# A change to a kernel

A Trainium2 kernel in raw Bass. Each change is traced through the code before it is run; then its result is given, and at the end why.

## The inputs

From the reference program:

~~~python
D_MODEL = 1024
BATCH = 1
SEQ = 1024
DEPTH = 1
DEC_BATCH = 8
DEC_SEQ = 4
PAST_LEN = 8192
PAGE_SIZE = 128
GLA_HEADS = 4
GLA_DK = D_MODEL // 8
GLA_DV = D_MODEL // 4
GLA_KW = GLA_HEADS * GLA_DK
GLA_VW = GLA_HEADS * GLA_DV
GLA_GATE_RANK = 16
GLA_GATE_TAU = 16.0
GLA_CHUNK = 64
GLA_NORM_EPS = 1e-5
RW_HEAD = 64
RW_HEADS = D_MODEL // RW_HEAD
RW_W = RW_HEADS * RW_HEAD
RW_DECAY_RANK = 64
RW_A_RANK = 64
RW_GATE_RANK = 128
RW_SHIFT_W = 3 * RW_W + RW_DECAY_RANK + RW_A_RANK + RW_GATE_RANK
RW_GN_EPS = 64e-5
O_GQ = 0
O_GK = O_GQ + GLA_KW
O_GV = O_GK + GLA_KW
O_GG = O_GV + GLA_VW
O_GA = O_GG + GLA_VW
O_RW = O_GA + GLA_GATE_RANK
O_MG = O_RW + RW_SHIFT_W
PROJ_W = O_MG + 2 * D_MODEL
R_R = 0
R_K = RW_W
R_V = 2 * RW_W
R_WL = 3 * RW_W
R_AL = R_WL + RW_DECAY_RANK
R_GL = R_AL + RW_A_RANK
PEER_HEADS = 8
PEER_NKEYS = 128
PEER_N = PEER_NKEYS * PEER_NKEYS
PEER_QHALF = 128
PEER_TOPK = 16
PEER_BLOCK = 128
NORM_EPS = 1e-6
kernel_name = 'hybrid_gla_rwkv7_peer_step'
~~~

The reference program's inputs, by name, type and shape:

~~~text
x_prompt: float32 [1, 1024, 1024]
x_sample: float32 [8, 4, 1024]
c_prompt: float32 [1, 1024]
c_sample: float32 [8, 1024]
state_gla: float32 [1, 8, 4, 128, 256]
state_rwkv: float32 [1, 8, 16, 64, 64]
state_shift: float32 [1, 8, 3328]
w_ada: float32 [1, 1024, 6144]
b_ada: float32 [1, 6144]
g_pre_mix: float32 [1, 1024]
g_post_mix: float32 [1, 1024]
g_pre_ffn: float32 [1, 1024]
g_post_ffn: float32 [1, 1024]
w_in: float32 [1, 1024, 8464]
w_gla_gate: float32 [1, 16, 512]
b_gla_gate: float32 [1, 512]
g_gla_norm: float32 [1, 1024]
mu_shift: float32 [1, 3328]
rw_w0: float32 [1, 1024]
rw_w2: float32 [1, 64, 1024]
rw_a0: float32 [1, 1024]
rw_a2: float32 [1, 64, 1024]
rw_g2: float32 [1, 128, 1024]
rw_k_k: float32 [1, 1024]
rw_k_a: float32 [1, 1024]
rw_r_k: float32 [1, 16, 64]
rw_gn_w: float32 [1, 1024]
rw_gn_b: float32 [1, 1024]
w_b_gla: float32 [1, 1024, 1024]
w_b_rw: float32 [1, 1024, 1024]
w_out: float32 [1, 1024, 1024]
peer_wq: float32 [1, 1024, 2048]
peer_keys: float32 [1, 8, 2, 128, 128]
peer_u: float32 [1, 16384, 1024]
peer_v: float32 [1, 16384, 1024]
~~~

## The kernel

This version passes the check below. Parts that the changes do not touch are left out, as marked.

~~~python
from contextlib import ExitStack
import numpy as np
import concourse.bass as bass
from concourse import mybir
F32 = mybir.dt.float32
U32 = mybir.dt.uint32
F32R = mybir.dt.float32r
ALU = mybir.AluOpType
ACT = mybir.ActivationFunctionType
AX = mybir.AxisListType
P = 128
D = 1024
KD = D // P
SEQ = 1024
NB, NT = 8, 4
NS = NB * NT
M = SEQ + NS
NSEQ = 1 + NB
G3 = M // 3
TILES = SEQ // P
# ... lines 21 to 23 left out
def split(eng, hi, lo, x, masked, link):
    link(eng.tensor_scalar(masked.bitcast(U32), x.bitcast(U32), HIGH_BITS, None, ALU.bitwise_and))
    eng.tensor_copy(hi, masked)
    link(eng.tensor_tensor(lo, x, masked, ALU.subtract))
# ... lines 28 to 38 left out
    def sem(self, name):
        return self.nc.alloc_semaphore(name=f"{self.name}_{name}")
class Chain:
    def __init__(self, eng, sem):
        self.eng, self.sem, self.base, self.n = eng, sem, 0, 0
    def link(self, ins):
        self.n += 1
        ins.then_inc(self.sem, 1)
        self.eng.wait_ge(self.sem, self.base + self.n)
# ... lines 48 to 54 left out
        self.before, self.per = self.n, per
# ... lines 56 to 59 left out
def modulation(nc, t, xT, modT):
    CG = 12
    LAG = CG - (TILES + 1)
    with ExitStack() as ctx:
# ... lines 64 to 67 left out
        bias = s.sb("bias", [1, 6 * D])
# ... lines 69 to 74 left out
        sq = s.sb("sq", [P, D])
        ssq = s.sb("ssq", [P, TILES + 1])
        eps = s.sb("eps", [P, 1])
# ... lines 78 to 84 left out
        cleared, x_ready, turned = s.sem("cleared"), s.sem("x_ready"), s.sem("x_turned")
# ... lines 86 to 91 left out
        own, own_act = s.sem("vector_chain"), s.sem("scalar_chain")
        def cols(i):
            return slice(i * P, i * P + P) if i < TILES else slice(SEQ, M)
        with nc.Block() as block:
            @block.sync
            def _(sp):
                sp.dma_start(cT[:, :], t["cT"]).then_inc(small_in, 16)
                sp.dma_start(bias[:, :], t["b_ada"]).then_inc(small_in, 16)
                for n in range(4):
                    sp.dma_start(gains[:, n, :], t["gains"][n:n + 1, :].broadcast_to([NSEQ, D])).then_inc(small_in, 16)
# ... lines 102 to 113 left out
            def _(act):
                ch = Chain(act, own_act)
                act.wait_ge(small_in, 96)
                act.activation(sg[:, :], cT[:, :], ACT.Exp, scale=-1.0).then_inc(expd, 1)
                act.wait_ge(x_in, 48)
                act.wait_ge(cleared, 2)
# ... lines 120 to 124 left out
                for g in range(CG):
                    i = g - LAG
                    if i + 1 >= 0 and i + 1 <= TILES:
                        v, r = (x[:, i + 1, :], ssq[:, i + 1:i + 2]) if i + 1 < TILES else (xs[:, :], ssq[0:NS, TILES:TILES + 1])
                        act.activation(v, v, ACT.Copy, scale=r).then_inc(x_ready, 1)
# ... lines 130 to 140 left out
            def _(dve):
                ch = Chain(dve, own)
                dve.memset(eps[:, :], NORM_EPS).then_inc(cleared, 1)
                dve.memset(ssq[:, :], 1.0).then_inc(cleared, 1)
# ... lines 145 to 196 left out
def load_mod(eng, t, dst, row, samples, sem):
    if not samples:
        eng.dma_start(dst[:, :], t["mod"][0:1, row, :].broadcast_to([P, D])).then_inc(sem, 16)
        return
    for b in range(NB):
        eng.dma_start(dst[b * NT:(b + 1) * NT, :],
                      t["mod"][1 + b:2 + b, row, :].broadcast_to([NT, D])).then_inc(sem, 16)
def projection(nc, t, xT, modT):
# ... lines 205 to 208 left out
    with ExitStack() as ctx:
# ... lines 210 to 217 left out
        og = s.sb("og", [16, M])
# ... lines 219 to 227 left out
        own = s.sem("vector_chain")
        with nc.Block() as block:
            @block.sync
            def _(sp):
# ... lines 232 to 247 left out
                sp.dma_start(t["gaT"], og[:, :]).then_inc(stored[0], 16)
# ... lines 249 to 251 left out
            def _(act):
                for g in range(3):
                    c0, c1 = g * G3, min((g + 1) * G3, SEQ)
                    for k in range(KD):
                        last = act.activation(xT[:, k, c0:c1], xT[:, k, c0:c1], ACT.Identity,
                                              scale=modT[:, 0, k, 0:1], bias=modT[:, 1, k, 0:1])
                    last.then_inc(shifted, 1)
                def evacuate(i, first):
                    for n in range(W):
# ... lines 261 to 263 left out
                        act.copy(o[:, n, 0:G3], acc[n][:, 0, 0:G3]).then_inc(first_out, 1)
# ... lines 265 to 268 left out
                act.copy(og[:, 0:G3], acc[0][0:16, 0, 0:G3]).then_inc(first_out, 1)
            @block.vector
            def _(dve):
# ... lines 272 to 276 left out
                def split_w(i, n):
                    dve.wait_ge(w_in[n], i * 16 + 16)
                    split(dve, w2[0][:, n, :, :], w2[1][:, n, :, :], w[:, n, :, :], masked[:, :, 0:P], ch.link)
                    dve.sem_inc(w_split, 1)
                split_w(0, 0)
                for g in range(3):
                    dve.wait_ge(shifted, g + 1)
                    tokens = slice(g * G3, (g + 1) * G3)
                    split(dve, *(part[:, :, tokens] for part in hT), xT[:, :, tokens], masked[:, :, :], ch.link)
                    dve.sem_inc(hT_ready, 1)
                split_w(0, 1)
                dve.wait_ge(wg_in, 16)
                split(dve, wg2[0][:, :, :], wg2[1][:, :, :], wg[:, :, :], masked[:, :, 0:16], ch.link)
                def evacuate(i, first, more):
                    for n in range(W):
# ... lines 292 to 296 left out
                        dve.tensor_copy(o[:, n, G3:M].rearrange("p (g c) -> p g c", g=2),
                                        acc[n][:, 1:3, 0:G3]).then_inc(rest_out, 1)
# ... lines 299 to 305 left out
                dve.tensor_copy(og[:, G3:M].rearrange("p (g c) -> p g c", g=2),
                                acc[0][0:16, 1:3, 0:G3]).then_inc(rest_out, 1)
            @block.tensor
            def _(pe):
                def project(n, wn, m, first=False):
                    for g in range(3):
                        if first:
                            pe.wait_ge(hT_ready, g + 1)
                        for k in range(KD):
                            last = matmul3(pe, acc[n][0:m, g, 0:G3], [part[:, k, :] for part in wn],
                                           [part[:, k, g * G3:(g + 1) * G3] for part in hT],
# ... lines 317 to 331 left out
def front(nc, t):
    with ExitStack() as ctx:
        s = Stage(nc, ctx, "front")
        xT = s.sb("xT", [P, KD, M])
        modT = s.sb("modT", [P, 2, KD, NSEQ])
        with nc.cleanup_on_exit():
            modulation(nc, t, xT, modT)
# ... lines 339 to 363 stand in the diff
    with ExitStack() as ctx:
        s = Stage(nc, ctx, "gla")
        ident = s.sb("ident", [P, P])
        mask = s.sb("mask", [P, P])
        mask_s = s.sb("mask_s", [NS, NS])
        seq_rows = s.sb("seq_rows", [NS, NB])
        starts = s.sb("starts", [P, M])
        gaT = s.sb("gaT", [16, M])
        wz = s.sb("wz", [16, GH, P])
        cst = s.sb("cst", [P, GH, 3])
        qk = s.sb("qk", [P, 2, M])
        vg = [s.sb(f"vg{n}", [P, 4, M]) for n in range(2)]
        S_in = s.sb("S_in", [P, NB, GV])
        S_out = s.sb("S_out", [P, NB, GV])
        z = s.sb("z", [P, M])
        sp_ = s.sb("softplus", [P, M])
        B = s.sb("B", [P, M])
        up, dn, rest = s.sb("exp_up", [P, M]), s.sb("exp_down", [P, M]), s.sb("exp_rest", [P, M])
        ends = s.sb("ends", [P, 2, SEQ // GC + NB])
        qe, ke, k2 = ([s.sb(f"{name}{n}", [P, M]) for n in range(2)] for name in ("qe", "ke", "k2"))
# ... lines 384 to 386 left out
        at = s.sb("at", [P, 2, P])
        o = [s.sb(f"o{n}", [P, 2, M]) for n in range(2)]
        og = s.sb("og", [P, 2, M])
        sq, sig, rstd = s.sb("sq", [P, 2, M]), s.sb("sig", [P, 2, M]), s.sb("rstd", [P, M])
        ones = s.sb("ones", [P, P])
        eps = s.sb("eps", [P, 1])
# ... lines 393 to 404 stand in the diff
        for step in STEPS:
            count[step[0]] = count.get(step[0], 0) + 1
            number[step] = count[step[0]]
        tiles = [step[1:] for step in STEPS if step[0] == "turn"]
        assert tiles == [step[1:] for step in STEPS if step[0] == "o"]
        zb_users = [step for step in STEPS if step[0] in ("z", "ms")]
        states = [(h, 2 * x + n if kind == "st" else CH + x) for kind, h, x in STEPS if kind in ("st", "ss")
                  for n in range(2 if kind == "st" else 1)]
        def upto(kind, h, x=0):
            return number[kind, h, x]
        def state_at(h, j):
            return states.index((h, j)) + 1
        def last_state(h, i):
            return state_at(h, 2 * i + 1 if i < TILES else CH + NB - 1)
# ... lines 419 to 425 left out
        g_cols = lambda g: slice(g * G3, (g + 1) * G3)
        with nc.Block() as block:
            @block.sync
            def _(sp):
                def load_qk(h):
                    for n in range(2):
                        sp.dma_start(qk[:, n, :], t["pT"][h + n * GH]).then_inc(qk_in, 16)
                def load_vg(h):
                    for n in range(2):
                        sp.dma_start(vg[h % 2][:, n, :], t["pT"][h * 2 + (2 * GH + n)]).then_inc(vg_in[h % 2], 16)
                        sp.dma_start(vg[h % 2][:, 2 + n, :], t["pT"][h * 2 + (4 * GH + n)]).then_inc(vg_in[h % 2], 16)
                def load_states(h):
# ... lines 438 to 463 stand in the diff
                        sp.wait_ge(scaled, 3 * (h + 2))
# ... lines 465 to 501 stand in the diff
                        n = upto("turn", h, x) - 1
                        rows = P if x < TILES else NS
                        act.wait_ge(turned, n + 1)
                        before = kv_before(h, x)
                        if before:
                            act.wait_ge(o_summed, upto("o", *before))
                            act.wait_ge(s_summed, last_state(*before))
                        act.copy(turned_kv(h, x)[0:rows, :], tb[0:rows, n % 2, 0:3 * P]).then_inc(kv_ready, 1)
                    elif kind == "o":
                        n = upto("o", h, x) - 1
# ... lines 512 to 541 stand in the diff
                    dve.wait_ge(ends_ready, h + 1)
                    kvs = s_b[:, n % 2, 0:GV]
                    if j >= CH:
                        b = j - CH
                        if b == 0:
                            dve.wait_ge(states_in, 32 * (h + 1))
                            if h:
                                dve.wait_ge(s_stored, 16 * h)
                        dve.scalar_tensor_tensor(out=S_out[:, b, :], in0=S_in[:, b, :], scalar=ends[:, h % 2, j:j + 1],
                                                 in1=kvs, op0=ALU.mult, op1=ALU.add).then_inc(S_ready, 1)
                        return
                    if j >= 4:
                        dve.wait_ge(o_summed, upto("o", h, (j - 3) // 2))
                    elif j == 3:
                        if h:
                            dve.wait_ge(p_stored, 16 * h)
                    elif h:
                        dve.wait_ge(o_summed, upto("o", h - 1, TILES - 1))
                    if j:
                        dve.wait_ge(S_ready, state_at(h, j - 1))
                        dve.scalar_tensor_tensor(out=S[:, (j + 1) % 4, :], in0=S[:, j % 4, :], scalar=ends[:, h % 2, j:j + 1],
                                                 in1=kvs, op0=ALU.mult, op1=ALU.add).then_inc(S_ready, 1)
                    else:
                        dve.tensor_copy(S[:, 1, :], kvs).then_inc(S_ready, 1)
                for kind, h, x in STEPS:
                    if kind == "z":
                        dve.wait_ge(z_summed, 3 * h + x + 1)
                        if h:
                            dve.wait_ge(softplus_ready, h)
                        dve.tensor_scalar(z[:, g_cols(x)], zb[:, 0:G3], cst[:, h, 0:1], None,
                                          ALU.add).then_inc(z_read, 1)
                    elif kind == "sums":
                        dve.wait_ge(softplus_ready, h + 1)
# ... lines 575 to 581 stand in the diff
                            Bc = B[:, c0:c1].rearrange("p (j c) -> p j c", c=c)
                            last = dve.tensor_tensor(rest[:, c0:c1].rearrange("p (j c) -> p j c", c=c),
# ... lines 584 to 602 stand in the diff
                                          ALU.mult).then_inc(at_ready, 1)
                    elif kind == "st":
                        state(h, 2 * x)
                        state(h, 2 * x + 1)
                    elif kind == "ks":
                        n = upto("turn", h, TILES) - 1
                        dve.wait_ge(kv_ready, n + 1)
                        if h:
                            dve.wait_ge(s_summed, last_state(h - 1, TILES))
                        dve.tensor_tensor(k2s[:, :, :], kv_s[:, 0:P].unsqueeze(1).broadcast_to([NS, NB, P]),
                                          seq_rows[:, :].unsqueeze(2).broadcast_to([NS, NB, P]),
# ... lines 614 to 635 stand in the diff
                    if n:
                        kind, h, x = zb_users[n - 1]
                        pe.wait_ge(z_read if kind == "z" else ms_read, 3 * h + x + 1)
                def state(h, j, lhsT, rhs):
                    n = state_at(h, j) - 1
                    if n >= 2:
                        pe.wait_ge(S_ready, n - 1)
                    pe.matmul(s_b[:, n % 2, 0:GV], lhsT, rhs, start=True, stop=True).then_inc(s_summed, 1)
                for step in STEPS:
                    kind, h, x = step
                    if kind == "z":
# ... lines 647 to 653 stand in the diff
                        last.then_inc(ms_summed, 1)
                    elif kind == "turn":
                        n = upto("turn", h, x) - 1
# ... lines 657 to 662 stand in the diff
                            last = pe.transpose(tb[0:rows, n % 2, m * P:(m + 1) * P], src[:, c0:c0 + rows], ident[:, :])
                        last.then_inc(turned, 1)
                        if n:
                            pe.wait_ge(at_ready, n)
                        pe.matmul(at_b[0:rows, 0:rows], ke[h % 2][:, c0:c0 + rows], qe[h % 2][:, c0:c0 + rows],
                                  start=True, stop=True).then_inc(at_summed, 1)
                    elif kind == "st":
                        n = upto("turn", h, x) - 1
# ... lines 671 to 674 left out
                    elif kind == "ss":
                        n = upto("turn", h, TILES) - 1
                        pe.wait_ge(kv_ready, n + 1)
                        pe.wait_ge(k2s_ready, h + 1)
                        state(h, CH + x, k2s[:, x, :], kv_s[:, P:3 * P])
                    elif kind == "o":
                        n = upto("o", h, x) - 1
# ... lines 682 to 684 left out
                        if n >= 2:
                            pe.wait_ge(o_ready, n - 1)
# ... lines 687 to 689 left out
                        if x < TILES:
                            for j in (2 * x, 2 * x + 1):
                                if j:
                                    pe.wait_ge(S_ready, state_at(h, j - 1))
                                    for m in range(2):
                                        c = m * rows + (j % 2) * GC
                                        last = pe.matmul(o_b[:, n % 2, c:c + GC], S[:, j % 4, m * P:(m + 1) * P],
                                                         qe[h % 2][:, j * GC:(j + 1) * GC], start=False, stop=True,
                                                         skip_group_check=True)
                        else:
                            pe.wait_ge(states_in, 32 * (h + 1))
                            for b in range(NB):
                                for m in range(2):
                                    c = m * rows + b * NT
                                    last = pe.matmul(o_b[:, n % 2, c:c + NT], S_in[:, b, m * P:(m + 1) * P],
                                                     qe[h % 2][:, c0 + b * NT:c0 + (b + 1) * NT], start=False, stop=True,
                                                     skip_group_check=True)
                        last.then_inc(o_summed, 1)
RC, RH = 64, 64
PAIRS = 8
RW0 = 24
CHUNKS = SEQ // RC + 1
MW = CHUNKS * RC
QUADS = ((0, 4), (4, 4), (8, 4), (12, 4), (16, 1))
LEVELS = 5
DECAY = -float(np.exp(-0.5))
def rw_levels(q):
# ... lines 717 to 722 stand in the diff
        return [("turn", *quads[i], r) for r in range(3)] if i < len(quads) else []
    def gen(i):
        return [(kind, *quads[i], None) for kind in ("gen", "g0", "g1", "g2")] if i < len(quads) else []
    def inverse(i):
        if i >= len(quads):
            return []
        q = quads[i][1]
        return [(kind, *quads[i], (l, d)) for l in range(rw_levels(q)) for kind in "PT" for d in range(rw_duos(q))]
    def chunks(i):
        c0, n = QUADS[quads[i][1]]
        return [(kind, *quads[i], c) for c in range(c0, c0 + n) for kind in "XUS"]
    def some(j, *names):
        return [(name, j, 0, None) for name in names] if 0 <= j < PAIRS else []
    def expand(j, *parts):
        return [("expand", j, part, None) for part in parts] if j < PAIRS else []
    def others(j, q, i):
        t, g = turn(i + 1), gen(i + 2)
        if q == 0:
            return ((expand(j, 4) if j else []) + some(j - 1, "mean", "sq") + some(j + 1, "lerp0") + t + some(j - 1, "var")
                    + g + some(j + 1, "mix0") + some(j - 1, "scale", "gate") + some(j, "bonus"))
        if q == 1:
            return (some(j + 1, "w") + t + some(j + 1, "lerp1", "a", "mix1") + g
                    + some(j + 1, "lerp2", "mix2", "kk", "scan"))
        if q == 2:
            return some(j + 1, "km") + t + some(j + 1, "norm") + g + some(j + 1, "exps", "kkn") + expand(j + 1, 0)
        if q == 3:
            return t + expand(j + 1, 1) + g + expand(j + 1, 2)
# ... lines 750 to 759 stand in the diff
    with ExitStack() as ctx:
        s = Stage(nc, ctx, "rw")
        ident = s.sb("ident", [P, RH])
        strict = s.sb("strict", [P, 2, RC])
        incl = s.sb("incl", [P, 2, RC])
        first_l = s.sb("first_l", [P, RC])
        first_u = s.sb("first_u", [P, RC])
        join = s.sb("join", [P, LEVELS, RC])
# ... lines 768 to 771 left out
        cst = s.sb("cst", [P, PAIRS, 10])
        keep_k = s.sb("keep_k", [P, PAIRS])
# ... lines 774 to 786 left out
        ends = s.sb("ends", [P, 2, SEQ // RC + NB])
# ... lines 788 to 810 left out
        eps = s.sb("eps", [P, 2])
        zb = s.ps("zb", [P, 3, 512])
# ... lines 813 to 816 left out
        NAMES = ("consts_in first_in rest_in g2_in states_in cleared idents_ready sho_ready lerped mixed sg_ready av_ready "
                 "kk_ready squares ss_ready rn_ready L_ready km_ready exps_ready ends_ready kkn_ready scaled "
# ... lines 819 to 823 left out
        sem = {n: s.sem(n) for n in NAMES}
        (consts_in, first_in, rest_in, g2_in, states_in, cleared, idents_ready, sho_ready, lerped, mixed, sg_ready, av_ready,
# ... lines 826 to 830 left out
         shift_stored, out_stored, stored, own, own_act, wa_ready) = (sem[n] for n in NAMES)
# ... lines 832 to 840 left out
        def at(kind, j, q=0, detail=None):
# ... lines 842 to 844 left out
        def sums(kind, j):
# ... lines 846 to 858 left out
        with nc.Block() as block:
            @block.sync
            def _(sp):
                for dst, name in ((ident, "rw_ident"), (strict, "rw_strict"), (incl, "rw_incl"), (first_l, "rw_first_l"),
# ... lines 863 to 868 left out
                    if len(src.shape) == 3:
                        sp.dma_start(dst[:, :, :], src).then_inc(consts_in, 16)
                    else:
                        sp.dma_start(dst[:, :], src).then_inc(consts_in, 16)
                for n in range(2):
                    sp.dma_start(raw[n], t["pT"][RW0 + 24 + n]).then_inc(consts_in, 16)
# ... lines 875 to 877 left out
                sp.wait_ge(cleared, CLEARED)
                def load_first(j):
                    sp.dma_start(raw[0], t["pT"][j + RW0]).then_inc(first_in, 16)
                    sp.dma_start(sh[:, :, :], t["rw_sh"][j]).then_inc(first_in, 16)
                    sp.dma_start(w2a2[:, :], t["w2a2"][j]).then_inc(first_in, 16)
# ... lines 883 to 887 left out
                def load_states(j):
                    for n in range(2):
                        sp.dma_start(S_in[HALVES[n], :, :], t["state_rwkv"][j][n]).then_inc(states_in, 16)
# ... lines 891 to 899 left out
                sp.wait_ge(w_summed, sums("a", 0))
                load_first(1)
                for j in range(PAIRS):
                    if j + 1 < PAIRS:
                        sp.wait_ge(scaled, at("expand", j, NQ - 1))
                        sp.wait_ge(ends_ready, j + 1)
# ... lines 906 to 912 left out
                    if j + 2 < PAIRS:
                        sp.wait_ge(mixed, at("mix2", j + 1))
                        sp.wait_ge(w_summed, sums("a", j + 1))
                        load_first(j + 2)
                    sp.wait_ge(S_ready, (j + 1) * (C - 1))
# ... lines 918 to 925 left out
                sp.wait_ge(out_ready, PAIRS)
                sp.dma_start(t["orT"][PAIRS - 1], d[:, :]).then_inc(out_stored, 16)
                sp.wait_ge(shift_stored, 16 * (PAIRS + 1))
                sp.wait_ge(stored, 64 * PAIRS)
                sp.wait_ge(out_stored, 16 * PAIRS)
            def samples(ap):
                return ap[:, SEQ:M].rearrange("p (b c) -> p b c", c=NT)
            @block.scalar
            def _(act):
                ch = Chain(act, own_act)
                act.wait_ge(consts_in, 16 * CONSTS)
# ... lines 937 to 942 left out
                for kind, j, q, x in STEPS:
                    n = QUADS[q][1]
                    if kind == "lerp0":
                        act.wait_ge(first_in, (j + 1) * 48)
# ... lines 947 to 953 left out
                    elif kind == "w":
                        act.wait_ge(w_summed, sums("w", j))
                        if j:
                            act.wait_ge(scaled, at("expand", j - 1, NQ - 1))
                        act.activation(g3(sg[:, 0:M]), zb[:, :, 0:G3], ACT.Sigmoid, bias=cst[:, j, 3:4]).then_inc(sg_ready, 1)
                    elif kind == "a":
                        act.wait_ge(w_summed, sums("a", j))
                        act.activation(g3(av[:, 0:M]), zb[:, :, 0:G3], ACT.Sigmoid, bias=cst[:, j, 4:5]).then_inc(av_ready, 1)
                    elif kind == "kk":
# ... lines 963 to 965 left out
                        act.activation(rn[:, :], kk[:, 0:M], ACT.Square).then_inc(squares, 1)
                    elif kind == "norm":
                        act.wait_ge(ss_ready, j + 1)
                        ch.link(act.activation(rn[:, :], rn[:, :], ACT.Ln, scale=2.0 ** 32))
                        act.activation(rn[:, :], rn[:, :], ACT.Exp, scale=-0.5, bias=eps[:, 1:2]).then_inc(rn_ready, 1)
                    elif kind == "exps":
# ... lines 972 to 974 left out
                        act.activation(Lp[:, :], Lp[:, :], ACT.Exp, scale=DECAY).then_inc(exps_ready, 1)
                    elif kind == "kkn":
                        act.wait_ge(exps_ready, j + 1)
# ... lines 978 to 980 left out
                        act.copy(ends[:, j % 2, C - 1:C - 1 + NB], Ei[:, SEQ + NT - 1:M:NT]).then_inc(ends_ready, 1)
                    elif kind == "expand":
                        c0, m, cols = part_cols(q)
                        act.wait_ge(mixed, at("mix2", j))
                        if j:
                            act.wait_ge(o_summed, last_chunk(j - 1, q))
                        act.copy(vE[:, cols], V[:, cols]).then_inc(v_kept, 1)
                    elif kind == "turn":
                        act.wait_ge(turned, at("turn", j, q, x))
                        act.copy(nat[x][q][:, 0:n, :], zb[:, x, 0:n * RC].rearrange("p (i s) -> p i s", i=n)).then_inc(nat_ready, 1)
# ... lines 991 to 995 left out
                    elif kind == "X":
                        act.wait_ge(x_summed, at("X", j, q, x))
                        act.copy(Xs[:, :], x_b).then_inc(x_ready, 1)
                        if 0 < x < C - 1:
                            act.wait_ge(ends_ready, j + 1)
                            act.wait_ge(S_ready, j * (C - 1) + x)
                            act.activation(Su[:, :], S[:, x % 2, :], ACT.Copy, scale=ends[:, j % 2, x:x + 1]).then_inc(Su_ready, 1)
                    elif kind == "S" and (x % 8 == 7 or x == C - 1):
                        act.wait_ge(o_summed, at("S", j, q, x))
# ... lines 1005 to 1007 left out
                        act.copy(oT[:, first * RC:(x + 1) * RC], o_b[:, (3 * j + x // 8) % 2, 0:(x + 1 - first) * RC]).then_inc(o_ready, 1)
                    elif kind == "sq":
# ... lines 1010 to 1012 left out
                        act.activation(rn[:, :], d[:, :], ACT.Square).then_inc(d_squared, 1)
                    elif kind == "var":
                        act.wait_ge(w_summed, sums("var", j))
                        ch.link(act.activation(g3(rn[:, :]), zb[:, :, 0:G3], ACT.Ln, bias=eps[:, 0:1]))
                        act.activation(rn[:, :], rn[:, :], ACT.Exp, scale=-0.5).then_inc(rstd_ready, 1)
            @block.vector
            def _(dve):
                ch = Chain(dve, own)
                for buf in (R[:, M:MW], K[:, M:MW], V[:, M:MW], sg[:, M:MW], kk[:, M:MW], av[:, M:MW], a_seq[:, :]):
                    dve.memset(buf, 0.0).then_inc(cleared, 1)
                dve.memset(eps[:, 0:1], 64e-5).then_inc(cleared, 1)
                dve.memset(eps[:, 1:2], 16.0 * float(np.log(2.0))).then_inc(cleared, 1)
                dve.wait_ge(consts_in, 16 * CONSTS)
                dve.tensor_copy(T0[:, :, :, :, :].rearrange("p d a c s -> p (d a c) s"),
                                ident[:, :].unsqueeze(1).broadcast_to([P, 8, RC])).then_inc(cleared, 1)
                dve.wait_ge(cleared, CLEARED)
# ... lines 1029 to 1041 left out
                dve.sem_inc(wa_ready, 1)
                for kind, j, q, x in STEPS:
                    n = QUADS[q][1]
                    smp = q == NQ - 1
                    if kind[:4] == "lerp":
                        m = int(kind[4])
                        if m == 0:
                            dve.wait_ge(first_in, (j + 1) * 48)
# ... lines 1050 to 1205 left out
            def _(pe):
# ... lines 1207 to 1221 left out
                for step in STEPS:
# ... lines 1223 to 1325 left out
                    elif kind == "S":
# ... lines 1327 to 1334 left out
                        turn = 3 * j + x // 8
# ... lines 1336 to 1363 left out
def merge(nc, t):
    with ExitStack() as ctx:
# ... lines 1366 to 1441 left out
        with ExitStack() as ctx2:
# ... lines 1443 to 1447 left out
            sq = free[:, 11 * D:12 * D]
            ss = s.sb("ss", [P, 2])
            eps = s.sb("eps", [P, 1])
            (cleared, turned, y_summed, rstd1, rstd2, x2_ready, h2_ready, y_read, oc, oa) = (
                s.sem(n) for n in ("cleared", "mt_ready", "y_summed", "rstd1", "rstd2", "x2_ready",
                                   "h2_ready", "y_read", "vector_chain", "scalar_chain"))
# ... lines 1454 to 1557 left out
DENSE = 4
ND = DENSE * P
UNITS = (TILES - DENSE) * HEADS
# ... lines 1561 to 1565 left out
class OldRouter:
# ... lines 1567 to 1593 left out
    def sums(self, dve, ch):
# ... lines 1595 to 1612 left out
    def exps(self, act):
# ... lines 1614 to 1617 left out
class Router:
# ... lines 1619 to 1682 left out
    def exps(self, act):
# ... lines 1684 to 1687 left out
def weave(*streams):
    streams = list(streams)
# ... lines 1690 to 1693 left out
def peer_routes(nc, t, hT_d):
    with ExitStack() as ctx:
# ... lines 1696 to 1717 left out
        turns = [k for i in range(DENSE) for k in (i, DENSE + i)] + [TILES]
# ... lines 1719 to 1735 left out
        with nc.Block() as block:
# ... lines 1737 to 1774 left out
            def _(act):
                act.wait_ge(consts_in, 16 * 2)
                def turn(tile):
# ... lines 1778 to 1838 left out
            def _(dve):
                ch = Chain(dve, own)
                dve.wait_ge(consts_in, 16 * 2)
                for r in range(ROUTES + 2):
                    streams = []
# ... lines 1844 to 1879 left out
            def _(pe):
                pe.wait_ge(consts_in, 16 * 2)
                def turn(tile):
# ... lines 1883 to 1957 left out
def peer_experts(nc, t, hT_d):
    with ExitStack() as ctx:
# ... lines 1960 to 1974 left out
        ss, eps = s.sb("ss", [P, 1 + DENSE]), s.sb("eps", [P, 1])
# ... lines 1976 to 2005 left out
        with nc.Block() as block:
            @block.sync
            def _(sp):
# ... lines 2009 to 2047 left out
                for U in range(UNITS):
# ... lines 2049 to 2051 left out
                    upto = last_route[min(U + 1, UNITS - 1)]
# ... lines 2053 to 2090 left out
            def _(act):
# ... lines 2092 to 2097 left out
                def exps(c):
# ... lines 2099 to 2133 left out
            def _(dve):
# ... lines 2135 to 2213 left out
                for U in range(ALL):
                    tile = U // HEADS if U < UNITS else TILES_G
                    steps = dense(U) if U < UNITS else iter(())
# ... lines 2217 to 2272 left out
            def _(pe):
# ... lines 2274 to 2281 left out
                def sums(m):
# ... lines 2283 to 2327 left out
def masks():
# ... lines 2329 to 2336 left out
    before = pos[:, None] < t[None]
    seq_pos = (pos[:, None] // NT == t[None] // NT) & (pos[:, None] < NS) & (t[None] < NS)
    upto = pos[:, None] <= t[None]
# ... lines 2340 to 2364 left out
def layout(i):
# ... lines 2366 to 2374 left out
    rest = np.concatenate([w[:, :ga0], w[:, ga0 + 16:]], 1)
# ... lines 2376 to 2420 left out
~~~

## The check

Each version is built for the chip and then run in the instruction-level simulator with its race detector on. The run must end, and the outputs must be finite and agree with the reference within bounds. A version can fail by a data race, a semaphore race, a deadlock, NaN or inf, wrong values, a read of memory that it has not written, or a refusal by the build. The simulator fills memory that was never written with NaN and refuses most reads of bytes that still belong to an earlier tile.

## Change 1, to the kernel above

~~~diff
--- before.py
+++ after.py
@@ -339,25 +339,27 @@
         projection(nc, t, xT, modT)
 GH, GV, GC = 4, 256, 64
 GLA_ORDER = (
-    "etespotsepoteesepoteeseotpeseotepeseotepeseotpso",
+    "tpexspeotxpesxpotepxseotpxepsexotpesxpotepxsepotxepsxeotpxepso",
 )
 def gla_steps():
     def prepare(h):
-        return ([("z", h, g) for g in range(3)] + [(kind, h, 0) for kind in ("soft", "sums", "exps", "expand")]) if h < GH else []
+        return ([("z", h, g) for g in range(3)]
+                + [(kind, h, 0) for kind in ("abs", "exp", "log", "sums", "up", "down", "rest", "ends", "qe", "ke", "k2")]
+                ) if h < GH else []
+    def samples(h):
+        return [("turn", h, TILES), ("o", h, TILES), ("ks", h, 0)] + [("ss", h, b) for b in range(NB)]
     def end(h):
-        if h < 0:
-            return []
-        return ([("turn", h, TILES), ("o", h, TILES), ("ks", h, 0)] + [("ss", h, b) for b in range(NB)] + [("sq", h, 0)]
-                + [("ms", h, g) for g in range(3)] + [("rstd", h, 0), ("og", h, 0)])
+        return ([("sig", h, 0), ("sig", h, 1), ("gate", h, 0)] + [(kind, h, g) for g in range(3) for kind in ("sq", "ms")]
+                + [("rstd", h, 0)] + [("og", h, g) for g in range(3)]) if h >= 0 else []
     def stream(which, h):
         return {"t": [("turn", h, i) for i in range(TILES)], "s": [("st", h, i) for i in range(TILES)],
-                "o": [("o", h, i) for i in range(TILES)], "p": prepare(h + 1), "e": end(h - 1)}[which]
+                "o": [("o", h, i) for i in range(TILES)], "x": samples(h), "p": prepare(h + 1), "e": end(h - 1)}[which]
     relative = lambda which, h: [(kind, head - h, x) for kind, head, x in stream(which, h)]
-    whole = {which: iter(relative(which, 1)) for which in "tsope"}
+    whole = {which: iter(relative(which, 1)) for which in "tsoxpe"}
     turns = [(which, next(whole[which])) for which in "".join(GLA_ORDER)]
     steps = prepare(0)
     for h in range(GH):
-        have = {which: relative(which, h) for which in "tsope"}
+        have = {which: relative(which, h) for which in "tsoxpe"}
         steps += [(kind, head + h, x) for which, (kind, head, x) in turns if (kind, head, x) in have[which]]
     return steps + end(GH - 1)
 def gla(nc, t):
@@ -393,12 +395,12 @@
         tb, o_b, s_b = (s.ps(name, [P, 2, 512]) for name in ("tb", "o_b", "s_b"))
         zb, at_b = s.ps("zb"), s.ps("at_b")
         CH = SEQ // GC
-        (consts_in, qk_in, states_in, cleared, z_summed, z_read, softplus_ready, B_ready, exps_ready, ends_ready, scaled,
+        (first_in, consts_in, qk_in, states_in, cleared, z_summed, z_read, softplus_ready, B_ready, exps_ready, ends_ready, scaled,
          turned, at_summed, kv_ready, at_ready, k2s_ready, s_summed, S_ready, o_summed, o_ready, squares_ready, ms_summed, ms_read,
-         rstd_ready, og_ready, p_stored, s_stored, og_stored, own, own_act) = (s.sem(n) for n in (
-             "consts_in qk_in states_in cleared z_summed z_read softplus_ready B_ready exps_ready ends_ready scaled "
+         sig_ready, gate_ready, rstd_ready, og_ready, p_stored, s_stored, og_stored, own, own_act) = (s.sem(n) for n in (
+             "first_in consts_in qk_in states_in cleared z_summed z_read softplus_ready B_ready exps_ready ends_ready scaled "
              "turned at_summed kv_ready at_ready k2s_ready s_summed S_ready o_summed o_ready squares_ready ms_summed ms_read "
-             "rstd_ready og_ready p_stored s_stored og_stored vector_chain scalar_chain").split())
+             "sig_ready gate_ready rstd_ready og_ready p_stored s_stored og_stored vector_chain scalar_chain").split())
         vg_in = [s.sem(f"vg_in{n}") for n in range(2)]
         STEPS = gla_steps()
         count, number = {}, {}
@@ -438,26 +440,28 @@
                     for n in range(2):
                         sp.dma_start(S_in[:, 4 * n:4 * n + 4, :],
                                      t["state_gla"][h][:, 4 * n:4 * n + 4, :]).then_inc(states_in, 16)
-                sp.dma_start(gaT[:, :], t["gaT"]).then_inc(consts_in, 16)
-                sp.dma_start(wz[:, :, :], t["w_gate"].rearrange("h r p -> r h p")).then_inc(consts_in, 16)
-                sp.dma_start(cst[:, :, :], t["gla_cst"].rearrange("h p n -> p h n")).then_inc(consts_in, 16)
-                sp.dma_start(starts[:, :], t["starts"][:, 0:M].broadcast_to([P, M])).then_inc(consts_in, 16)
+                sp.dma_start(gaT[:, :], t["gaT"]).then_inc(first_in, 16)
+                sp.dma_start(wz[:, :, :], t["w_gate"].rearrange("h r p -> r h p")).then_inc(first_in, 16)
+                sp.dma_start(cst[:, :, :], t["gla_cst"].rearrange("h p n -> p h n")).then_inc(first_in, 16)
+                sp.dma_start(starts[:, :], t["starts"][:, 0:M].broadcast_to([P, M])).then_inc(first_in, 16)
                 load_qk(0)
                 load_vg(0)
                 for dst, name in ((ident, "ident"), (mask, "gla_mask"), (mask_s, "gla_mask_s"), (seq_rows, "seq_rows")):
                     sp.dma_start(dst[:, :], t[name]).then_inc(consts_in, 16)
+                load_states(0)
                 load_vg(1)
-                load_states(0)
                 sp.wait_ge(scaled, 3)
                 load_qk(1)
                 for h in range(GH):
+                    sp.wait_ge(S_ready, state_at(h, CH + NB - 1))
+                    sp.dma_start(t["new_gla_s"][h], S_out[:, :, :]).then_inc(s_stored, 16)
+                    if h + 1 < GH:
+                        sp.wait_ge(o_summed, upto("o", h, TILES))
+                        load_states(h + 1)
                     if h:
-                        sp.wait_ge(S_ready, state_at(h - 1, CH + NB - 1))
-                        sp.dma_start(t["new_gla_s"][h - 1], S_out[:, :, :]).then_inc(s_stored, 16)
-                        sp.wait_ge(o_summed, upto("o", h - 1, TILES))
-                        load_states(h)
-                        sp.wait_ge(og_ready, h)
-                        sp.dma_start(t["ogT"][h - 1], og[:, :, :]).then_inc(og_stored, 16)
+                        for g in range(3):
+                            sp.wait_ge(og_ready, 3 * (h - 1) + g + 1)
+                            sp.dma_start(t["ogT"][h - 1][:, :, g_cols(g)], og[:, :, g_cols(g)]).then_inc(og_stored, 16)
                         if h + 1 < GH:
                             load_vg(h + 1)
                     if h + 2 < GH:
@@ -465,37 +469,40 @@
                         load_qk(h + 2)
                     sp.wait_ge(S_ready, state_at(h, CH - 1))
                     sp.dma_start(t["new_gla_p"][h], S[:, CH % 4, :]).then_inc(p_stored, 16)
-                sp.wait_ge(S_ready, state_at(GH - 1, CH + NB - 1))
-                sp.dma_start(t["new_gla_s"][GH - 1], S_out[:, :, :]).then_inc(s_stored, 16)
-                sp.wait_ge(og_ready, GH)
-                sp.dma_start(t["ogT"][GH - 1], og[:, :, :]).then_inc(og_stored, 16)
+                for g in range(3):
+                    sp.wait_ge(og_ready, 3 * (GH - 1) + g + 1)
+                    sp.dma_start(t["ogT"][GH - 1][:, :, g_cols(g)], og[:, :, g_cols(g)]).then_inc(og_stored, 16)
                 sp.wait_ge(p_stored, 16 * GH)
                 sp.wait_ge(s_stored, 16 * GH)
-                sp.wait_ge(og_stored, 16 * GH)
+                sp.wait_ge(og_stored, 48 * GH)
             @block.scalar
             def _(act):
                 ch = Chain(act, own_act)
                 act.wait_ge(cleared, 2)
                 for kind, h, x in STEPS:
-                    if kind == "soft":
+                    if kind == "abs":
                         act.wait_ge(z_read, 3 * (h + 1))
                         if h:
                             act.wait_ge(B_ready, h)
                         ch.link(act.activation(sp_[:, :], z[:, :], ACT.Abs))
+                    elif kind == "exp":
                         ch.link(act.activation(sp_[:, :], sp_[:, :], ACT.Exp, scale=-1.0))
+                    elif kind == "log":
                         act.activation(sp_[:, :], sp_[:, :], ACT.Ln, bias=1.0).then_inc(softplus_ready, 1)
-                    elif kind == "exps":
+                    elif kind == "up":
                         act.wait_ge(B_ready, h + 1)
                         if h:
                             act.wait_ge(scaled, 3 * h)
                             act.wait_ge(ends_ready, h)
-                        act.activation(up[:, :], B[:, :], ACT.Exp, scale=1.0 / 16)
-                        act.activation(dn[:, :], B[:, :], ACT.Exp, scale=-1.0 / 16)
+                        act.activation(up[:, :], B[:, :], ACT.Exp, scale=1.0 / 16).then_inc(exps_ready, 1)
+                    elif kind == "down":
+                        act.activation(dn[:, :], B[:, :], ACT.Exp, scale=-1.0 / 16).then_inc(exps_ready, 1)
+                    elif kind == "rest":
                         act.activation(rest[:, :], rest[:, :], ACT.Exp, scale=1.0 / 16).then_inc(exps_ready, 1)
-                    elif kind == "expand":
-                        act.wait_ge(exps_ready, h + 1)
+                    elif kind == "ends":
+                        act.wait_ge(exps_ready, 3 * h + 1)
                         if h >= 2:
-                            act.wait_ge(S_ready, state_at(h - 2, CH + NB - 1))
+                            act.wait_ge(S_ready, max(state_at(h - 2, CH + NB - 1), state_at(h - 2, CH - 1)))
                         act.copy(ends[:, h % 2, 0:CH], up[:, GC - 1:SEQ:GC])
                         act.copy(ends[:, h % 2, CH:CH + NB], up[:, SEQ + NT - 1:M:NT]).then_inc(ends_ready, 1)
                     elif kind == "turn":
@@ -512,30 +519,34 @@
                         rows = P if x < TILES else NS
                         act.wait_ge(o_summed, n + 1)
                         if h >= 2:
-                            act.wait_ge(og_ready, h - 1)
+                            act.wait_ge(og_ready, 3 * (h - 1))
                         act.copy(o[h % 2][:, :, x * P:x * P + rows],
                                  o_b[:, n % 2, 0:2 * rows].rearrange("p (a c) -> p a c", a=2)).then_inc(o_ready, 1)
+                    elif kind == "sig":
+                        act.wait_ge(vg_in[h % 2], 64 * (h // 2 + 1))
+                        if h:
+                            act.wait_ge(gate_ready, h)
+                        act.activation(sig[:, x, :], vg[h % 2][:, 2 + x, :], ACT.Sigmoid).then_inc(sig_ready, 1)
                     elif kind == "sq":
-                        act.wait_ge(o_ready, upto("o", h, TILES))
+                        act.wait_ge(o_ready, max(upto("o", h, i) for i in range(TILES + 1)
+                                                 if i * P < (x + 1) * G3 and (i + 1) * P > x * G3))
                         if h:
-                            act.wait_ge(ms_summed, 3 * h)
-                        act.activation(sq[:, :, :], o[h % 2][:, :, :], ACT.Square).then_inc(squares_ready, 1)
+                            act.wait_ge(ms_summed, 3 * (h - 1) + x + 1)
+                        act.activation(sq[:, :, g_cols(x)], o[h % 2][:, :, g_cols(x)], ACT.Square).then_inc(squares_ready, 1)
                     elif kind == "ms":
                         act.wait_ge(ms_summed, 3 * h + x + 1)
                         if h:
-                            act.wait_ge(og_ready, h)
-                        act.activation(rstd[:, g_cols(x)], zb[:, 0:G3], ACT.Ln,
-                                       bias=eps[:, :]).then_inc(ms_read, 1)
+                            act.wait_ge(og_ready, 3 * (h - 1) + x + 1)
+                        act.activation(rstd[:, g_cols(x)], zb[:, 0:G3], ACT.Ln, bias=eps[:, :]).then_inc(ms_read, 1)
                     elif kind == "rstd":
                         act.wait_ge(ms_read, 3 * (h + 1))
-                        act.activation(rstd[:, :], rstd[:, :], ACT.Exp, scale=-0.5)
-                        act.activation(sig[:, :, :], vg[h % 2][:, 2:4, :], ACT.Sigmoid).then_inc(rstd_ready, 1)
+                        act.activation(rstd[:, :], rstd[:, :], ACT.Exp, scale=-0.5).then_inc(rstd_ready, 1)
             @block.vector
             def _(dve):
                 ch = Chain(dve, own)
                 dve.memset(ones[:, :], 1.0 / GV).then_inc(cleared, 1)
                 dve.memset(eps[:, :], 1e-5).then_inc(cleared, 1)
-                dve.wait_ge(consts_in, 16 * 8)
+                dve.wait_ge(first_in, 16 * 4)
                 def state(h, j):
                     n = state_at(h, j) - 1
                     dve.wait_ge(s_summed, n + 1)
@@ -575,7 +586,7 @@
                         ch.link(dve.scalar_tensor_tensor(out=sp_[:, :], in0=z[:, :], scalar=0.0, in1=sp_[:, :],
                                                          op0=ALU.min, op1=ALU.subtract))
                         if h:
-                            dve.wait_ge(exps_ready, h)
+                            dve.wait_ge(exps_ready, 3 * h)
                             dve.wait_ge(scaled, 3 * h)
                         ch.link(dve.tensor_tensor_scan(B[:, :], starts[:, :], sp_[:, :], 0.0, ALU.mult, ALU.add))
                         for c0, c1, c in ((0, SEQ, GC), (SEQ, M, NT)):
@@ -584,19 +595,25 @@
                                                      Bc[:, :, c - 1:c].broadcast_to([P, (c1 - c0) // c, c]), Bc, ALU.subtract)
                         ch.link(last)
                         dve.sem_inc(B_ready, 1)
-                    elif kind == "expand":
-                        dve.wait_ge(exps_ready, h + 1)
+                    elif kind == "qe":
+                        dve.wait_ge(exps_ready, 3 * h + 1)
                         dve.wait_ge(qk_in, 32 * (h + 1))
                         if h >= 2:
-                            dve.wait_ge(o_summed, upto("o", h - 2, TILES))
+                            dve.wait_ge(o_summed, max(upto("o", h - 2, i) for i in range(TILES + 1)))
                         dve.scalar_tensor_tensor(out=qe[h % 2][:, :], in0=qk[:, 0, :], scalar=float(P) ** -0.5, in1=up[:, :],
                                                  op0=ALU.mult, op1=ALU.mult).then_inc(scaled, 1)
+                    elif kind == "ke":
+                        dve.wait_ge(exps_ready, 3 * h + 2)
                         dve.tensor_tensor(ke[h % 2][:, :], qk[:, 1, :], dn[:, :], ALU.mult).then_inc(scaled, 1)
+                    elif kind == "k2":
+                        dve.wait_ge(exps_ready, 3 * h + 3)
                         dve.tensor_tensor(k2[h % 2][:, :], qk[:, 1, :], rest[:, :], ALU.mult).then_inc(scaled, 1)
                     elif kind == "turn":
                         n = upto("turn", h, x) - 1
                         rows, allowed = (P, mask) if x < TILES else (NS, mask_s)
                         dve.wait_ge(at_summed, n + 1)
+                        if n == 0:
+                            dve.wait_ge(consts_in, 16 * 4)
                         if n >= 2:
                             dve.wait_ge(o_summed, upto("o", *tiles[n - 2]))
                         dve.tensor_tensor(at[0:rows, n % 2, 0:rows], at_b[0:rows, 0:rows], allowed[:, :],
@@ -614,22 +631,26 @@
                                           ALU.mult).then_inc(k2s_ready, 1)
                     elif kind == "ss":
                         state(h, CH + x)
-                    elif kind == "og":
-                        dve.wait_ge(rstd_ready, h + 1)
+                    elif kind == "gate":
+                        dve.wait_ge(sig_ready, 2 * (h + 1))
                         dve.wait_ge(vg_in[h % 2], 64 * (h // 2 + 1))
-                        dve.wait_ge(o_ready, upto("o", h, TILES))
                         gate = vg[h % 2][:, 2:4, :]
                         for n in range(2):
                             last = dve.scalar_tensor_tensor(out=gate[:, n, :], in0=gate[:, n, :], scalar=cst[:, h, 1 + n:2 + n],
-                                                            in1=rstd[:, :], op0=ALU.mult, op1=ALU.mult)
+                                                            in1=sig[:, n, :], op0=ALU.mult, op1=ALU.mult)
                         ch.link(last)
+                        dve.sem_inc(gate_ready, 1)
+                    elif kind == "og":
+                        dve.wait_ge(rstd_ready, h + 1)
                         if h:
-                            dve.wait_ge(og_stored, h * 16)
-                        ch.link(dve.tensor_tensor(og[:, :, :], o[h % 2][:, :, :], gate, ALU.mult))
-                        dve.tensor_tensor(og[:, :, :], og[:, :, :], sig[:, :, :], ALU.mult).then_inc(og_ready, 1)
+                            dve.wait_ge(og_stored, 48 * (h - 1) + 16 * (x + 1))
+                        third = og[:, :, g_cols(x)]
+                        ch.link(dve.tensor_tensor(third, o[h % 2][:, :, g_cols(x)],
+                                                  rstd[:, g_cols(x)].unsqueeze(1).broadcast_to([P, 2, G3]), ALU.mult))
+                        dve.tensor_tensor(third, third, vg[h % 2][:, 2:4, g_cols(x)], ALU.mult).then_inc(og_ready, 1)
             @block.tensor
             def _(pe):
-                pe.wait_ge(consts_in, 16 * 8)
+                pe.wait_ge(first_in, 16 * 4)
                 pe.wait_ge(cleared, 2)
                 def take_zb(step):
                     n = zb_users.index(step)
@@ -647,7 +668,7 @@
                         take_zb(step)
                         pe.matmul(zb[:, 0:G3], wz[:, h, :], gaT[:, g_cols(x)], start=True, stop=True).then_inc(z_summed, 1)
                     elif kind == "ms":
-                        pe.wait_ge(squares_ready, h + 1)
+                        pe.wait_ge(squares_ready, 3 * h + x + 1)
                         take_zb(step)
                         for n in range(2):
                             last = pe.matmul(zb[:, 0:G3], ones[:, :], sq[:, n, g_cols(x)], start=(n == 0), stop=(n == 1))
@@ -657,6 +678,8 @@
                         c0, rows = x * P, P if x < TILES else NS
                         pe.wait_ge(scaled, 3 * (h + 1))
                         pe.wait_ge(vg_in[h % 2], 64 * (h // 2 + 1))
+                        if n == 0:
+                            pe.wait_ge(consts_in, 16 * 4)
                         if n >= 2:
                             pe.wait_ge(kv_ready, n - 1)
                         for m, src in enumerate((k2[h % 2], vg[h % 2][:, 0, :], vg[h % 2][:, 1, :])):
@@ -717,6 +740,10 @@
     return LEVELS if q < 4 else 1
 def rw_duos(q):
     return 2 if q < 4 else 1
+RW_ORDER = (
+    "ooiiciioooooiiocciioiooiociciiocoiicicoiiciioiciciociicooocoiooicioioocoiciiciciociicoiiciiciioociio",
+    "ocoioiocicicoociioccooiciicicoiciiociioooicooocoicicociciciciiciciciicoiooioiiciooocoioiciiii",
+)
 def rw_steps():
     quads = [(j, q) for j in range(PAIRS) for q in range(len(QUADS))]
     def turn(i):
@@ -750,10 +777,18 @@
         return t + g + expand(j + 1, 3)
     steps = some(0, "lerp0", "mix0", "lerp1", "mix1", "lerp2", "mix2", "w", "a", "kk", "scan", "km", "norm", "exps", "kkn")
     steps += expand(0, 0, 1, 2, 3, 4) + turn(0) + gen(0) + inverse(0) + gen(1)
-    for i, (j, q) in enumerate(quads):
-        streams = [chunks(i), inverse(i + 1), others(j, q, i)]
-        placed = [((n + 0.5) / len(s), k, x) for k, s in enumerate(streams) for n, x in enumerate(s)]
-        steps += [x for _, _, x in sorted(placed, key=lambda p: p[:2])]
+    per_pair = len(QUADS)
+    def stream(which, j):
+        found = []
+        for q in range(per_pair):
+            i = j * per_pair + q
+            found += {"c": chunks(i), "i": inverse(i + 1), "o": others(j, q, i)}[which]
+        return [(kind, pair - j, q, x) for kind, pair, q, x in found]
+    whole = {which: iter(stream(which, 1)) for which in "cio"}
+    turns = [(which, next(whole[which])) for which in "".join(RW_ORDER)]
+    for j in range(PAIRS):
+        have = {which: stream(which, j) for which in "cio"}
+        steps += [(kind, pair + j, q, x) for which, (kind, pair, q, x) in turns if (kind, pair, q, x) in have[which]]
     return steps + some(PAIRS - 1, "mean", "sq", "var", "scale", "gate")
 HALVES = (slice(0, RH), slice(RH, P))
 def rwkv(nc, t):
~~~

### Trace

1. The diff, hunk by hunk.
- GLA_ORDER and `gla_steps`: a new string. Sample steps get their own stream "x"; `prepare` and `end` are cut into finer steps.
- Semaphores: adds `first_in`, `sig_ready`, `gate_ready`.
- SP: the first four loads go to `first_in`. The S_out store and S_in reload move to the same head. `og` is stored in three thirds.
- ACT: soft becomes abs/exp/log, exps becomes up/down/rest, and there are sig steps, thirds of sq and an `ends` step.
- DVE: qe/ke/k2, gate, and `og` by thirds with a new `og_stored` threshold.
- PE: the `first_in` wait, late `consts_in` waits, and `squares_ready` per third.
- RW_ORDER: a fixed interleave of streams c, i and o.

2. Does GLA_ORDER use each stream exactly? It has 62 letters: t 8, s 8, o 8, x 11, p 14, e 13. The streams have 8, 8, 8, 3+8=11, 3+11=14, and 2+1+6+1+3=13. All match. Turn order is 0, TILES, 1, ..., 7 and o order is 0, TILES, 1, ..., 7. `assert tiles == ...` holds.

3. Positions within head h: turn0 1, turnT 4, st0 5, o0 8, turn1 9, oT 10, gate(h-1) 12, st1 13, ks 14, o1 16, ss0 20, log 25, sums 28, up 34, rstd(h-1) 45, ends 46, og0 50, qe 51, og1 54, ss7 57, ke 58, og2 59, k2 60, st7 61, o7 62. Can the S ring stall? For j=5 (st2, position 21) DVE waits on o(h,1), at 16. For j=7 (st3, 29) it waits on o(h,2), at 23. For j=15 (st7, 61) it waits on o(h,6), at 55. None waits forward.

4. Can SP's new order stall anything? Iteration h waits for ss7(h) at 57, then `o_summed` for oT at 10, og(h-1) at 59, k2(h+1) at 60 and st7 at 61, so p is stored at the end of head h. DVE needs `p_stored` 16*h only at j=3 of the next head. PE oT(h+1) needs `states_in` 32*(h+2), loaded after ss7(h). Vg of h+1 arrives after og2(h-1), before turn0(h+1). No cycle appears. S_in is reloaded after both of its readers: DVE through `S_ready`, PE through `o_summed`.

5. Is the consts split safe? `first_in` receives 4×16=64 and all waits ask for 64. `consts_in` receives 64 and PE and DVE ask for 64 at turn n=0. `seq_rows` is first used at ks, later on DVE. The first z step needs gaT, wz and cst, and sums needs starts; all are in the first group. This closes.

6. Are up, down and rest ordered? "up" waits `B_ready` h+1, `scaled` 3*h and `ends_ready` h. Down and rest follow on the strict FIFO ACT queue. Readers ask for 3h+1, 3h+2 and 3h+3, all incremented by ACT alone. DVE sums waits `exps_ready` 3*h before overwriting B and rest. Abs to exp to log is joined by `ch.link`. This closes on those waits.

7. Sig and gate: ACT fills both halves, `sig_ready` reaches 2(h+1), and DVE overwrites vg[2:4] after that wait. The next head's sig waits `gate_ready` h. The write is followed by `ch.link(last)`, so og reads a finished gate. PE transposes only vg planes 0 and 1. This closes.

8. Squares by thirds: x=0 spans columns 0..351, tiles 0 to 2; x=2 spans 704..1055, tiles 5 to 8. The o_ready maximum is o2 for the first and o7 for the last. The direct o_ready wait in og is gone, but `rstd_ready` follows `ms_read` 3(h+1), which follows all squares, the last having waited for o7. The sq overwrite waits `ms_summed` 3(h-1)+x+1, the PE reader of that third. `rstd` waits for the matching old `og_ready`. This closes.

9. zb users run z(h+1,0..2), then ms(h-1,0..2). Each `take_zb` waits for the preceding user's read count. At position 2 the preceding user is ms(h-2,2), from the earlier head. The single zb bank is never shared at one time.

10. The `og` stores. SP issues, for g = 0, 1, 2, `sp.wait_ge(og_ready, 3 * (h - 1) + g + 1)` and a DMA with `.then_inc(og_stored, 16)`. No wait on `og_stored` stands between them. DVE asks for `og_stored, 48 * (h - 1) + 16 * (x + 1)`. For h=1 the thresholds are 16, 32 and 48. Which increment meets 16? All three stores of head 0 add to the same semaphore. SP reaches them only after ss7(1), at 57; og0 at 50 and og1 at 54 are already issued then, so at least the first two stores go out nearly back to back.

11. Could issue order make 16 mean the first third? The Trainium skill's DMA page states that completion is not FIFO per issuing engine, and that two DMAs in flight sharing a semaphore can fill each other's count: one semaphore per in-flight slot. Engine completions of thirds 1 and 2 can add up to 16 while third 0 is still being read. DVE's `third = og[:, :, g_cols(0)]` would then overwrite its source.

12. Does another path order it? DVE og0(1) also waits `rstd_ready` 2, which goes back through ACT and PE work, never to a wait on `og_stored`. The reload of vg shows that SP issued the stores. SP waits on `og_stored` only at the end, for `48 * GH`. The old threshold `h * 16` had one store per head, the next issued only after the waiting step, so it was exact. Now x=0 and x=1 are likely ambiguous for h=1, 2 and 3; x=2 asks for the full 48*h. The suspicion follows through to a semaphore race.

13. RW_ORDER: per pair, c needs 17*3=51. i needs 3*20+2+20=82. o needs 16+15+12+9+8=60. The total is 193. Relative order within each stream is kept. The cross-stream waits of P, T, X, U and S are in left-out lines, so their ordering cannot be confirmed here.

14. Weighing. Counts, ring reuse and SP order in the GLA part close. The clearest fault is the partial wait on `og_stored`: several unordered DMA increments can meet 48(h-1)+16. It arises on every schedule as a missing order, whether or not bytes are actually damaged, so a race detector would most likely name it as a semaphore race ahead of the data race on `og` that follows from it. The remaining doubt is whether the detector treats stores of one queue as ordered, which would let the version pass. The unseen rwkv waits are a lesser doubt. The forecast is a semaphore race.

Verdict before the run: it fails with a semaphore race (chance of passing: 31 in 100).

### Result

The version failed with a semaphore race.

~~~text
SemaphoreRace: DVE (I-2329) waits for semaphore $130 gla_og_stored >= 112, which can be met by SP (I-1214) (incremented it to 112) and also by SP (I-1218) (incremented it to 144): on hardware the wait may pass after either.
~~~

## Trying a fix

Steps 10 to 12 found this fault. In the message, 112 is 48*(h-1)+16*(x+1) at h=3, x=0; SP's increments to 112 and 144 are head 2's first and last thirds. Each third needs its own semaphore and a threshold of 16*h.

~~~diff
--- before.py
+++ after.py
@@ -398,8 +398,9 @@
         (first_in, consts_in, qk_in, states_in, cleared, z_summed, z_read, softplus_ready, B_ready, exps_ready, ends_ready, scaled,
          turned, at_summed, kv_ready, at_ready, k2s_ready, s_summed, S_ready, o_summed, o_ready, squares_ready, ms_summed, ms_read,
-         sig_ready, gate_ready, rstd_ready, og_ready, p_stored, s_stored, og_stored, own, own_act) = (s.sem(n) for n in (
+         sig_ready, gate_ready, rstd_ready, og_ready, p_stored, s_stored, own, own_act) = (s.sem(n) for n in (
              "first_in consts_in qk_in states_in cleared z_summed z_read softplus_ready B_ready exps_ready ends_ready scaled "
              "turned at_summed kv_ready at_ready k2s_ready s_summed S_ready o_summed o_ready squares_ready ms_summed ms_read "
-             "sig_ready gate_ready rstd_ready og_ready p_stored s_stored og_stored vector_chain scalar_chain").split())
+             "sig_ready gate_ready rstd_ready og_ready p_stored s_stored vector_chain scalar_chain").split())
+        og_stored = [s.sem(f"og_stored{g}") for g in range(3)]
         vg_in = [s.sem(f"vg_in{n}") for n in range(2)]
         STEPS = gla_steps()
@@ -462,5 +463,5 @@
                         for g in range(3):
                             sp.wait_ge(og_ready, 3 * (h - 1) + g + 1)
-                            sp.dma_start(t["ogT"][h - 1][:, :, g_cols(g)], og[:, :, g_cols(g)]).then_inc(og_stored, 16)
+                            sp.dma_start(t["ogT"][h - 1][:, :, g_cols(g)], og[:, :, g_cols(g)]).then_inc(og_stored[g], 16)
                         if h + 1 < GH:
                             load_vg(h + 1)
@@ -472,8 +473,9 @@
                 for g in range(3):
                     sp.wait_ge(og_ready, 3 * (GH - 1) + g + 1)
-                    sp.dma_start(t["ogT"][GH - 1][:, :, g_cols(g)], og[:, :, g_cols(g)]).then_inc(og_stored, 16)
+                    sp.dma_start(t["ogT"][GH - 1][:, :, g_cols(g)], og[:, :, g_cols(g)]).then_inc(og_stored[g], 16)
                 sp.wait_ge(p_stored, 16 * GH)
                 sp.wait_ge(s_stored, 16 * GH)
-                sp.wait_ge(og_stored, 48 * GH)
+                for g in range(3):
+                    sp.wait_ge(og_stored[g], 16 * GH)
             @block.scalar
             def _(act):
@@ -644,5 +646,5 @@
                         dve.wait_ge(rstd_ready, h + 1)
                         if h:
-                            dve.wait_ge(og_stored, 48 * (h - 1) + 16 * (x + 1))
+                            dve.wait_ge(og_stored[x], 16 * h)
                         third = og[:, :, g_cols(x)]
                         ch.link(dve.tensor_tensor(third, o[h % 2][:, :, g_cols(x)],
~~~

Each semaphore now counts one third. Its next store follows `og_ready` from the `og` step that waited on it, so only the counted stores can meet 16*h; the final waits ask for 16*GH on each. Two more semaphores are allocated, a small risk against the 256 on the core, of which some are reserved. The larger risk is a fault hidden behind this one, likely in the `RW_ORDER` part, whose waits are mostly left out. Chance of passing: 77 in 100.

The patched version passed the check.

The run confirms that the patch cures the fault, though the patched version was not run on a chip. Each third now has its own semaphore, so the change keeps its storing by thirds; the price is two more semaphores. The forecast's larger risk, a hidden second fault, likely in the `RW_ORDER` part, rested on left-out waits and did not show in this check.

## Why change 1 failed

The deciding rule is on the Trainium skill's DMA page: a DMA's engines finish independently, so a partial total over several DMAs in flight does not say which one has landed. Before the change, each head had one store, and the next head's store was issued only after the wait.

A chip could be harmed (not run): DVE may overwrite a third of `og` that an unfinished store is still reading, so `ogT` of head 2 would receive wrong data.

The trace in hindsight. The forecast was right. Steps 10 and 11 decided it. Step 12 gave "h=1, 2 and 3" as ambiguous; the message names only h = 3, x = 0, and the waits for h=1 and 2 ran before it without a report.

Step 3 is false in "ss7 57, ke 58": counted in the string, `ke` is letter 57 and `ss7` letter 58. Steps 4 and 10 repeat "at 57". The conclusion stands, since `og0` at 50 and `og1` at 54 still come first.

Step 9's `ms(h-2,2)` holds at position 2 only for h = 2; for h = 0 and 1 the preceding user there is `z(h,2)`. `take_zb` waits for that user too, so the conclusion stands.

Step 13 left the rwkv waits open and did not count the letters of `RW_ORDER`; the patched version keeps that order and passed. Step 14's doubt, whether stores of one queue count as ordered, is settled: their completions do not here.

To carry over. When one DMA is cut into several that add to one semaphore, check every wait for a partial total: with the pieces in flight together, a partial total does not by itself show which piece has finished. Where nothing else has shown that the piece has finished, a wait for one piece alone needs a semaphore of its own, or the later pieces must be issued only after that wait or after that piece has finished.
